# A change to a kernel

A Trainium2 kernel in Tile. Each change is traced through the code before it is run; then its result is given, and at the end why.

## The inputs

From the reference program:

~~~python
D_MODEL = 1024
BATCH = 1
SEQ = 512
DEPTH = 2
GRID_W = 64
CTX_LEN = 256
MIX_W = D_MODEL
DA_HEAD_DIM = 64
DA_W = MIX_W // 2
DA_HEADS = DA_W // (2 * DA_HEAD_DIM)
FN_W = MIX_W - DA_W
FN_GROUPS = 4
FN_GW = FN_W // FN_GROUPS
Q_BLOCK = 128
ROPE_THETA = 10000.0
ROPE_AXIS_DIM = DA_HEAD_DIM // 2
HY_FILTER_EMB = 33
HY_FILTER_HIDDEN = 64
HY_DECAY_TARGET = 1e-2
HY_FAST_DECAY = 0.3
HY_SLOW_DECAY = 1.5
FFN_HIDDEN = ((8 * D_MODEL // 3 + 127) // 128) * 128
N_MOD = 6
LN_EPS = 1e-5
F32 = jnp.float32
kernel_name = 'hybrid_diffattn_fnet_hyena_convffn_dit'
~~~

The reference program's inputs, by name, type and shape:

~~~text
x: float32 [1, 512, 1024]
c: float32 [1, 1024]
ctx: float32 [1, 256, 1024]
c_ctx: float32 [1024]
mod_w: float32 [2, 1024, 6144]
mod_b: float32 [2, 6144]
ln1_g: float32 [2, 1024]
ln1_b: float32 [2, 1024]
ln2_g: float32 [2, 1024]
ln2_b: float32 [2, 1024]
ffn_w_in: float32 [2, 1024, 5632]
ffn_conv_w: float32 [2, 3, 5632]
ffn_conv_b: float32 [2, 5632]
ffn_w_out: float32 [2, 2816, 1024]
da_w_in: float32 [1, 1024, 2048]
da_w_out: float32 [1, 1024, 1024]
da_lam_q1: float32 [1, 64]
da_lam_k1: float32 [1, 64]
da_lam_q2: float32 [1, 64]
da_lam_k2: float32 [1, 64]
da_subln_g: float32 [1, 128]
hy_w_in: float32 [1, 1024, 3072]
hy_conv_w: float32 [1, 3, 3072]
hy_conv_b: float32 [1, 3072]
hy_f_w1: float32 [1, 33, 64]
hy_f_b1: float32 [1, 64]
hy_f_w2: float32 [1, 64, 64]
hy_f_b2: float32 [1, 64]
hy_f_w3: float32 [1, 64, 64]
hy_f_b3: float32 [1, 64]
hy_f_freq: float32 [1, 64]
hy_f_w4: float32 [1, 64, 2048]
hy_d: float32 [1, 1024]
hy_w_out: float32 [1, 1024, 1024]
~~~

## The kernel

This version passes the check below. Parts that the changes do not touch are left out, as marked.

~~~python
import math
from contextlib import ExitStack
import numpy as np
import concourse.bass as bass
import concourse.tile as tile
from concourse import mybir
from concourse.masks import make_identity
F32 = mybir.dt.float32
F32R = mybir.dt.float32r
AF = mybir.ActivationFunctionType
ALU = mybir.AluOpType
AX = mybir.AxisListType
PSUM = bass.MemoryType.PSUM
DRAM = bass.MemoryType.DRAM
D = 1024
L = 512
LC = 256
KD = D // 128
FH = 2816
NF = FH // 128
NH = 4
EPS = 1e-5
ALPHA = 4.0**0.25
LAM0 = 0.2
POST = 0.8
TWO_PI = 2.0 * math.pi
MAGIC = 12582912.0
# ... lines 28 to 30 left out
def r12(a):
    u = np.ascontiguousarray(a, np.float32).view(np.uint32)
    u = (u + np.uint32(0x7FF) + ((u >> np.uint32(12)) & np.uint32(1))) & np.uint32(0xFFFFF000)
    return u.view(np.float32)
def parts(a):
    a = np.asarray(a, np.float64)
    hi = r12(a.astype(np.float32))
    lo = r12((a - hi.astype(np.float64)).astype(np.float32))
    return np.stack([hi, lo])
# ... lines 40 to 93 left out
def layouts(I):
    A = {}
# ... lines 96 to 140 left out
class Trunk:
    WB = 4
    EARLY = 2
    PROG = "fAhAAfAxAAxAAhmxfMfnnfffnffftctctctc"
    SPOTS = "s1rrrrrr"
    def __init__(self, tc, I, out, dbg=None):
        self.tc, self.nc, self.I, self.out, self.dbg = tc, tc.nc, I, out, dbg or {}
    def dump(self, name, ap):
        if name in self.dbg:
            self.nc.sync.dma_start(self.dbg[name], ap)
    def pool(self, name, bufs=1, **kw):
        return self.tc.tile_pool(name=name, bufs=bufs, reuse_waits="tile", **kw)
    def bank(self, tag, bufs, name, n=1):
        shape = [128, 512] if n == 1 else [128, n, 512]
        return self.ps.tile(shape, F32, tag=tag, bufs=bufs, name=name)
    def h_tiles(self, name):
        return tuple(
            Halves([self.H.tile([128, 4, L], F32R, tag=f"h{x}{i}", name=f"{name}{x}{i}") for i in range(2)])
            for x in "hl"
        )
    def raw(self, src, name):
        t = self.W.tile([128, 2048], F32, tag="raw", bufs=3, name=name)
        self.nc.sync.dma_start(t if len(src.shape) == 2 else t.rearrange("p (k d) -> p k d", k=2), src)
        return t
    def constant(self, pool, src, shape, name, **kw):
        ts = []
        for i in range(2):
            t = pool.tile(shape, F32R, name=f"{name}{i}", **kw)
            self.nc.gpsimd.dma_start(t, src[i])
            ts.append(t)
        return ts
    def sub(self, lo, src, hi, eng="dve"):
        e = self.nc.vector if eng == "dve" else self.nc.gpsimd
        e.tensor_tensor(lo, src, hi.bitcast(F32), op=ALU.subtract)
    def split(self, hi, lo, src, eng="dve"):
        self.nc.scalar.copy(hi, src)
        self.sub(lo, src, hi, eng)
    def wtile(self, tag, shape, name):
        n = self.turn.get(tag, 0)
        self.turn[tag] = n + 1
        n %= sum(b for _, b in self.rings)
        for pool, bufs in self.rings:
            if n < bufs:
                return pool.tile(shape, F32R, tag=tag, bufs=bufs, name=name)
            n -= bufs
    def wsplit(self, raw, name, take=(None, None)):
        hs, ls = [], []
        for i in range(2):
            h, l = ((take[i] or self.wtile)(f"w{x}", [128, 1024], f"{name}{x}{i}") for x in "hl")
            self.split(h, l, raw[:, i * 1024 : (i + 1) * 1024])
            hs.append(h)
            ls.append(l)
        return hs, ls
    def mm3(self, ps, lh, ll, rh, rl, first=True, last=True):
        mm = self.nc.tensor.matmul
        mm(ps, ll, rh, start=first, stop=False, skip_group_check=True)
        mm(ps, lh, rl, start=False, stop=False, skip_group_check=True)
        mm(ps, lh, rh, start=False, stop=last, skip_group_check=True)
    def proj(self, outs, w):
        hs, ls = w
        for k in range(KD):
            for ps, col, th, tl, cols in outs:
                o = (k % 4) * 256 + col * 128
                self.mm3(
                    ps, hs[k // 4][:, o : o + 128], ls[k // 4][:, o : o + 128], th[:, k, cols], tl[:, k, cols],
                    k == 0, k == KD - 1,
                )
    def tiny(self, tag, n):
        t = self.sm.tile([128, n], F32, tag=tag, bufs=2, name=tag)
        return [t[:, i : i + 1] for i in range(n)]
    def rstd(self, r, var, eps, scale=1.0):
        nc = self.nc
        nc.scalar.activation(r, var, AF.Sqrt, bias=eps, scale=scale)
        nc.vector.reciprocal(r, r)
    def mod_jobs(self, l, piece):
        nc = self.nc
        acc = self.cst.tile([128, D], F32, tag="acc", name=f"acc{l}{piece}")
        nc.gpsimd.memset(acc, 0.0)
        nc.sync.dma_start(acc[0:1], self.I["modb"][l : l + 1, piece * D : (piece + 1) * D])
        for k in range(0, KD, 2):
            w = self.raw(self.I["modw"][l, piece, k : k + 2].rearrange("k p d -> p k d"), f"mw{l}{piece}{k}")
            for i in range(2):
                c = self.cT[:, k + i, 0:1]
                nc.vector.scalar_tensor_tensor(acc, w[:, i * D : (i + 1) * D], c, acc, op0=ALU.mult, op1=ALU.add)
            yield
        for _ in range(2):
            yield
        if piece in (2, 5):
            g = self.cst.tile([128, D], F32, tag="gate", name=f"g{l}{piece}")
            for h in range(2):
                ps = self.spare(f"pmr{h}")
                hs = slice(h * 512, (h + 1) * 512)
                nc.tensor.matmul(ps, self.ones, acc[:, hs], start=True, stop=True)
                nc.scalar.copy(g[:, hs], ps)
            self.mods[l, piece, 0] = g
        else:
            ps = self.spare("pmf")
            for m in range(KD):
                nc.tensor.matmul(
                    ps[:, 2 * m : 2 * m + 2], acc[:, m * 128 : (m + 1) * 128], self.ones[:, 0:2], start=True,
                    stop=True, skip_group_check=True,
                )
            m = self.mod_tile(l, piece, 0)
            nc.vector.tensor_scalar(m, ps[:, 0:16:2], 1.0 if piece in (1, 4) else 0.0, None, op0=ALU.add)
            self.mods[l, piece, 0] = m
        yield
    def mod_queue(self, pieces):
        for l, piece in pieces:
            yield from self.mod_jobs(l, piece)
    def mod_step(self, n=1):
        for _ in range(n):
            next(self.modq, None)
    def mod(self, l, piece):
        while (l, piece, 0) not in self.mods:
            next(self.modq)
        return self.mods[l, piece, 0]
    def mod_tile(self, l, piece, s):
        return self.cst.tile([128, KD], F32, tag=f"mod{piece}{s}", name=f"mod{l}{piece}{s}")
    def ln_rows(self, l, which, scale):
        rows = []
        for i in range(2):
            t = self.rows.tile([128, D], F32, tag=f"row{i}", name=f"ln{l}{which}{i}")
            self.nc.sync.dma_start(t, self.I["ln"][l, 2 * which + i : 2 * which + i + 1].broadcast_to((128, D)))
            if scale != 1.0:
                self.nc.gpsimd.tensor_scalar(t, t, scale, 0.0, op0=ALU.mult, op1=ALU.add)
            rows.append(t)
        return rows
    def run(self):
        nc, tc, I = self.nc, self.tc, self.I
        with ExitStack() as es:
            enter = es.enter_context
            self.cst = enter(tc.tile_pool(name="cst", bufs=1))
            self.sm = enter(tc.tile_pool(name="sm", bufs=1))
            self.W = enter(tc.tile_pool(name="W", bufs=1))
            self.rings, self.turn = [(self.W, self.WB)], {}
            self.H = enter(tc.tile_pool(name="H", bufs=1))
            self.dr = enter(tc.tile_pool(name="dr", bufs=1, space=DRAM))
            self.mods = {}
            self.modq = self.mod_queue([(0, 2), (0, 4), (0, 3)])
            hp = enter_pool(self.pool("hc", side="right"))
            ch = hp.pool.tile([128, KD, LC], F32R, name="ch")
            cl = hp.pool.tile([128, KD, LC], F32R, name="cl")
            with tc.tile_pool(name="ps0", bufs=1, space=PSUM) as self.ps:
                fp = enter_pool(self.pool("filt", side="right"))
                self.setup()
                with self.pool("start") as sp:
                    th, tl = self.start(sp, fp.pool, ch, cl)
                fp.close()
            mp = enter_pool(self.pool("mT"))
            mT = mp.pool.tile([128, 8, L], F32, name="mT")
            with self.pool("ps1", space=PSUM) as self.ps:
                self.spare = lambda name: self.bank("pj", 2, name)
                with self.pool("att") as self.p:
                    fp = self.attention(th, tl, ch, cl, mT, hp)
                fp.close()
            wp = enter_pool(self.pool("W2", side="right"))
            self.rings.append((wp.pool, 1))
            xp = enter_pool(self.pool("X0", side="right"))
            xs = self.x_tiles(xp.pool, [I["x"][t * 128 : (t + 1) * 128] for t in range(4)], ALPHA)
            pp = enter_pool(self.pool("ps2", space=PSUM))
            self.ps = pp.pool
            self.spare = lambda name: self.bank("big", 4, name, 2)[:, 0]
            with self.pool("tmp1", 4) as self.tmp, self.pool("rows1") as self.rows:
                th, tl = self.h_tiles("f0")
                self.mixed(0, mT, I["dao"], xs, th, tl)
            mp.close()
            self.modq = self.mod_queue([(0, 5), (1, 1), (1, 0)])
            th, tl = self.ffn(0, xs, th, tl, "m1")
            xd = self.dr.tile([4, 128, D], F32, name="xd")
            for t in range(4):
                nc.sync.dma_start(xd[t], xs[t])
            xp.close()
            self.modq = self.mod_queue([(1, 2), (1, 4), (1, 3)])
            vp = enter_pool(self.pool("yx"))
            y = vp.pool.tile([128, KD, L], F32, name="yx")
            with self.pool("hy") as p:
                pp = self.hyena(p, th, tl, y, pp)
            pp.close()
            xp = enter_pool(self.pool("X1", side="right"))
            xs = self.x_tiles(xp.pool, [xd[t] for t in range(4)], 1.0)
            pp = enter_pool(self.pool("ps4", space=PSUM))
            self.ps = pp.pool
            self.spare = lambda name: self.bank("big", 4, name, 2)[:, 0]
            with self.pool("tmp2", 4) as self.tmp, self.pool("rows2") as self.rows:
                th, tl = self.h_tiles("f1")
                self.mixed(1, y, I["hyo"], xs, th, tl)
            vp.close()
            self.modq = self.mod_queue([(1, 5)])
            self.ffn(1, xs, th, tl, None)
            xp.close()
            pp.close()
            wp.close()
    def x_tiles(self, pool, srcs, scale):
        xs = []
        for t, s in enumerate(srcs):
            x = pool.tile([128, D], F32, tag=f"x{t}", name=f"x{t}")
            self.nc.sync.dma_start(x, s)
            if scale != 1.0:
                self.nc.gpsimd.tensor_scalar(x, x, scale, 0.0, op0=ALU.mult, op1=ALU.add)
            xs.append(x)
        return xs
    def setup(self):
        nc, I = self.nc, self.I
        c16 = self.sm.tile([16, 128], F32, name="c16")
        nc.sync.dma_start(c16, I["cc"])
        self.pp = self.cst.tile([128, I["pp"].shape[1]], F32, name="pp")
        nc.scalar.dma_start(self.pp, I["pp"])
        self.ident = self.cst.tile([128, 128], F32, name="ident")
        make_identity(nc, self.ident)
        self.ones = self.cst.tile([128, 128], F32, name="ones")
        nc.vector.memset(self.ones, 1.0)
        self.eps = self.cst.tile([128, 2], F32, name="eps")
        nc.vector.memset(self.eps[:, 0:1], EPS)
        nc.vector.memset(self.eps[:, 1:2], EPS * ALPHA * ALPHA)
        nc.scalar.activation(c16, c16, AF.Silu)
        ps = self.bank("po", 1, "pc")
        nc.tensor.transpose(ps[:, 0:16], c16, self.ident[0:16, 0:16])
        self.cT = self.cst.tile([128, KD, 2], F32, name="cT")
        nc.vector.tensor_copy(self.cT, ps[:, 0:16].rearrange("p (s k) -> p k s", s=2))
    def start(self, p, fp, ch, cl):
        nc, I = self.nc, self.I
        fh, fl = self.h_tiles("flt")
        xn, mw = [], {}
        def load_mods(piece, k, pool, tag, bufs, n):
            w = pool.tile([128, n, D], F32, tag=tag, bufs=bufs, name=f"mw0{piece}{k}")
            nc.sync.dma_start(w, I["modw"][0, piece, k : k + n].rearrange("k p d -> p k d"))
            for i in range(n):
                mw[piece, k + i] = w[:, i]
        def load_x(i):
            src, ntok = (I["ctx"], 0) if i == 0 else (I["x"], 256 * (i - 1))
            xn.append(p.tile([128, 2, D], F32, tag=f"xn{i}", name=f"xin{i}"))
            nc.sync.dma_start(xn[i], src[ntok : ntok + 256].rearrange("(t p) d -> p t d", p=128))
        def norm(i):
            for t in range(2):
                x = xn[i][:, t]
                st = self.sm.tile([128, 2, 8], F32, tag=f"st{t}", bufs=2, name=f"st{i}{t}")
                for s in range(2):
                    nc.vector.bn_stats(st[:, s, 0:6], x[:, s * 512 : (s + 1) * 512])
                mu, var, r = (st[:, 0, 6:7], st[:, 0, 7:8], st[:, 1, 6:7])
                nc.vector.bn_aggr(st[:, 0, 6:8], st[:, :, 0:6])
                self.rstd(r, var, self.eps[:, 0:1])
                nc.vector.tensor_scalar(x, x, mu, r, op0=ALU.subtract, op1=ALU.mult)
        def mods(piece):
            ps = self.bank("pm", 1, f"pm{piece}", 2)
            for k in range(KD):
                w = mw[piece, k]
                for h in range(2):
                    nc.tensor.matmul(
                        ps[0:2, h], self.cT[:, k], w[:, h * 512 : (h + 1) * 512], start=(k == 0), stop=(k == KD - 1)
                    )
                yield
            m2 = p.tile([2, 2, 512], F32, tag="m2", name=f"m2{piece}")
            nc.scalar.copy(m2, ps[0:2])
            pt = self.bank("po", 1, f"pmt{piece}")
            for m in range(KD):
                nc.tensor.transpose(
                    pt[:, 2 * m : 2 * m + 2], m2[:, m // 4, (m % 4) * 128 : (m % 4 + 1) * 128], self.ident[0:2, 0:2]
                )
            for s in range(2):
                m = self.mod_tile(0, piece, s)
                o = MODB0 + piece * 8
                nc.vector.tensor_tensor(m, pt[:, s:16:2], self.pp[:, o : o + 8], op=ALU.add)
                if piece == 1:
                    nc.vector.tensor_scalar(m, m, 1.0, None, op0=ALU.add)
                self.mods[0, piece, s] = m
        def step(g, n):
            for _ in range(n):
                next(g, None)
        m0, m1, f = mods(0), mods(1), self.filters(p, fp, fh, fl)
        head = self.filter_head(fp)
        th, tl = self.h_tiles("m0")
        def fill(i, hi, lo):
            for k in range(KD):
                ks = slice(k * 128, (k + 1) * 128)
                sc, sh = (self.mods[0, x, 1 - i][:, k : k + 1] for x in (1, 0))
                n = L if i else LC
                pt = self.bank("sc", 5, "pt")[:, 0:n]
                for t in range(n // 128):
                    nc.tensor.transpose(pt[:, t * 128 : (t + 1) * 128], xn[i + t // 2][:, t % 2, ks], self.ident)
                f = p.tile([128, n], F32, tag=f"f{i}", bufs=2, name=f"f{i}{k}")
                if i:
                    nc.scalar.activation(f, pt, AF.Identity, scale=sc, bias=sh)
                else:
                    nc.vector.tensor_scalar(f, pt, sc, sh, op0=ALU.mult, op1=ALU.add)
                self.split(hi[:, k, :], lo[:, k, :], f)
                yield
        fx, fc = fill(1, th, tl), fill(0, ch, cl)
        spots = iter(self.SPOTS)
        nx, nm, nn = iter(range(3)), iter(range(8)), iter(range(3))
        for op in self.PROG:
            if op == "A":
                i = next(nm)
                w = next(spots)
                pool, tag, bufs = (self.W, "raw", 3) if w == "r" else (fp, "spec1", 1) if w == "s" else (p, f"xn{w}", 1)
                load_mods(i // 4, 2 * (i % 4), pool, tag, bufs, 2)
            elif op == "x":
                load_x(next(nx))
            elif op == "n":
                norm(next(nn))
            elif op == "m":
                step(m0, 9)
            elif op == "M":
                step(m1, 9)
            elif op == "h":
                step(head, 1)
            elif op == "t":
                step(fx, 2)
            elif op == "c":
                step(fc, 2)
            else:
                step(f, 1)
        return th, tl
    def sine(self, p, ps, i, out):
        nc = self.nc
        ab = p.tile([128, 2, 256], F32, tag="ev", bufs=2, name=f"sa{i}")
        a, b = ab[:, 0], ab[:, 1]
        nc.vector.tensor_scalar(a, ps, self.fb[:, i : i + 1], self.fb[:, 3:4], op0=ALU.add, op1=ALU.mult)
        nc.vector.tensor_scalar(b, a, 1.0 / TWO_PI, MAGIC, op0=ALU.mult, op1=ALU.add)
        nc.vector.tensor_scalar(b, b, -MAGIC, None, op0=ALU.add)
        for c in (C1, C2, C3):
            nc.vector.scalar_tensor_tensor(a, b, -c, a, op0=ALU.mult, op1=ALU.add)
        nc.vector.tensor_scalar(a, a, 3.1415925, -3.1415925, op0=ALU.min, op1=ALU.max)
        nc.scalar.activation(out, a, AF.Sin)
    def filter_head(self, p):
        nc, I = self.nc, self.I
        z = p.tile([66, 256], F32, tag="h", bufs=4, name="z")
        nc.sync.dma_start(z, I["k_z"])
        fw = p.tile([128, 3, 128], F32, tag="h", bufs=4, name="fw")
        nc.sync.dma_start(fw, I["fw"])
        fb = p.tile([128, 4], F32, name="fb")
        nc.sync.dma_start(fb, I["fb"])
        self.fb = fb
        yield
        cur = z
        for i in range(3):
            ps = self.bank("po", 1, "pz")[:, 0:256]
            nc.tensor.matmul(ps, fw[0:66, 0] if i == 0 else fw[:, i], cur, start=True, stop=True)
            nx = p.tile([128, 256], F32, tag="h", bufs=4, name=f"hd{i}")
            self.sine(p, ps, i, nx)
            cur = nx
        hi = p.tile([128, 256], F32R, tag="h", bufs=4, name="hdh")
        nc.scalar.copy(hi, cur)
        self.sub(cur, cur, hi)
        self.hst = p.tile([128, 2, 256], F32R, name="hst")
# ... lines 485 to 489 left out
    def filters(self, sp, p, fh, fl):
        nc, I = self.nc, self.I
        raw = p.tile([128, 2048], F32, tag="spec0", name="w4")
# ... lines 493 to 495 left out
        for i, op in enumerate((ALU.add, ALU.subtract)):
            w = sp.tile([128, D], F32, tag=f"w4{i}", name=f"w4{i}")
# ... lines 498 to 503 left out
        for i in range(2):
            spec.append(p.tile([128, 2048], F32R, tag=f"spec{i}", name=f"spec{i}"))
            nc.gpsimd.dma_start(spec[i], I["k_spec"][i])
        self.kd = self.dr.tile([4, 4, 128, 2, 256], F32, name="kd")
        self.rn = self.cst.tile([128, KD, 2], F32, name="rn")
        def load(qt):
            decs.append(p.tile([128, 4, 1, 256], F32, tag="dec", bufs=2, name=f"dec{qt}"))
            nc.sync.dma_start(decs[qt], I["k_decay"][qt])
        def parts(qt):
            o = 4 * (qt % 2)
            return (x[:, o : o + 4, :].rearrange("p t (b c) -> p t b c", b=2) for x in (fh, fl))
        def times(qt):
# ... lines 516 to 518 left out
            nacc = p.tile([128, 256], F32, tag="nacc", bufs=2, name=f"nacc{qt}")
            naccs.append(nacc)
            hh, hl = parts(qt)
            for tt in range(4):
# ... lines 523 to 527 left out
                h = p.tile([128, 2, 256], F32, tag="h", bufs=4, name=f"h{qt}{tt}")
# ... lines 529 to 541 left out
        def spectra(qt):
            hh, hl = parts(qt)
            for s, (q, o) in enumerate(((0, 3), (2, 1))):
                k2 = [p.tile([128, 2, 256], F32, tag=f"k2{i}", bufs=2, name=f"k2{qt}{s}{i}") for i in range(2)]
                for r in range(2):
# ... lines 547 to 554 left out
                    ev = p.tile([128, 256], F32, tag="ev", bufs=2, name="ev")
# ... lines 556 to 580 left out
    def attention(self, th, tl, ch, cl, mT, hp):
        nc, I, p = self.nc, self.I, self.p
        rope = p.tile([128, 2, L], F32, name="rope")
        nc.scalar.dma_start(rope, I["k_rope"])
        lam = p.tile([128, 4, 64], F32, tag="rsw", name="lam")
        nc.scalar.dma_start(lam, I["lam"].broadcast_to((128, 256)))
        nc.vector.tensor_tensor(lam[:, 0:2], lam[:, 0:2], lam[:, 2:4], op=ALU.mult)
        ls = self.sm.tile([128, 2], F32, name="ls")
        nc.vector.tensor_reduce(ls, lam[:, 0:2], axis=AX.X, op=ALU.add)
        nc.scalar.activation(ls, ls, AF.Exp)
        nlam = self.sm.tile([128, 1], F32, name="nlam")
        nc.vector.tensor_tensor(nlam, ls[:, 1:2], ls[:, 0:1], op=ALU.subtract)
        nc.vector.tensor_scalar(nlam, nlam, -LAM0, None, op0=ALU.add)
        gp = self.sm.tile([128, 1], F32, name="gp")
# ... lines 595 to 602 left out
        def fillers():
# ... lines 604 to 610 left out
            ft = p.tile([128, 2, 2, 128], F32R, tag="rsw", name="fc")
# ... lines 612 to 620 left out
        for b in range(4 * NH):
            h, t = divmod(b, 4)
            if t == 0:
                Q, K = self.split_qk(h)
# ... lines 625 to 631 left out
            last = cur
            self.mod_step(1 + b % 2)
        next(fill, None)
        if later:
# ... lines 636 to 641 left out
    def roped(self, ps, out, name):
        nc = self.nc
        s = self.p.tile([128, L], F32, tag="rsw", name=name)
        nc.vector.stream_shuffle(s, ps, [(i + 16) % 32 for i in range(32)])
        nc.vector.tensor_tensor(out, ps, self.rope[:, 0], op=ALU.mult)
        nc.vector.tensor_tensor(s, s, self.rope[:, 1], op=ALU.mult)
        nc.vector.tensor_tensor(out, out, s, op=ALU.add)
    def project_qk(self, h, ch, cl, th, tl):
# ... lines 650 to 654 left out
        q = p.tile([128, L], F32, tag="qr", name=f"qr{h}")
        self.roped(ps, q, f"q{h}")
        yield
        kf = p.tile([128, LC + L], F32, tag="kf", name=f"kf{h}")
# ... lines 659 to 666 left out
    def project_tokens(self, which, pair, srcs):
# ... lines 668 to 673 left out
        else:
            oh, ol = (p.tile([128, n, 256], F32R, tag=f"v{x}", bufs=2, name=name + x) for x in "hl")
# ... lines 676 to 689 left out
    def split_qk(self, h):
        nc, p = self.nc, self.p
        qr, kf = self.qk[h]
        Q, K = [], []
        for s in range(2):
            a, b = slice(64 * s, 64 * s + 64), slice(64 - 64 * s, 128 - 64 * s)
            qh = p.tile([128, L], F32R, tag=f"qh{s}", name=f"qh{h}{s}")
            ql = p.tile([128, L], F32R, tag=f"ql{s}", name=f"ql{h}{s}")
# ... lines 698 to 701 left out
            ks = p.tile([128, LC + L], F32R, tag=f"ks{s}", name=f"ks{h}{s}")
# ... lines 703 to 706 left out
        self.sums = self.sm.tile([128, 4], F32, tag="sums", bufs=2, name=f"sums{h}")
        return Q, K
    def softmax(self, h, t, Q, K):
        nc, p = self.nc, self.p
        LK = LC + L
# ... lines 712 to 724 left out
        for s in range(2):
            e.append(p.tile([128, LK], F32, tag=f"e{s}", bufs=2 - s, name=f"e{s}"))
# ... lines 727 to 731 left out
    def values(self, h, t, blk, e, sums, mT):
        nc, p = self.nc, self.p
        NK = (LC + L) // 128
        if t % 2 == 0:
            self.pt = [p.tile([128, NK, 256], F32R, tag=f"pt{i}", name=f"pt{h}{t}{i}") for i in range(2)]
# ... lines 737 to 751 left out
        if t == 1:
            self.sq = p.tile([128, L], F32, tag="sq", name=f"sq{h}")
# ... lines 754 to 769 left out
    def scale_heads(self, h, sums, mT):
        nc = self.nc
        pr = self.bank("pj", 2, "pr")
        for t in range(4):
            nc.tensor.matmul(
                pr[:, t * 128 : (t + 1) * 128], sums[:, t : t + 1].broadcast_to((128, 128)), self.ident, start=True,
                stop=True, skip_group_check=True,
            )
        nc.vector.scalar_tensor_tensor(mT[:, h], pr, self.gp, mT[:, h], op0=ALU.mult, op1=ALU.mult)
    def fourier(self, pair, fx, fs, fc, mT):
        nc = self.nc
        ax = {}
        for g in range(2):
            pa = self.bank("pj", 2, "pa")
            for i in range(4):
                ns = slice(g * 128, (g + 1) * 128)
                self.mm3(pa, fx[0][:, i, ns], fx[1][:, i, ns], fs[0][:, i], fs[1][:, i], i == 0, i == 3)
            ax[g] = self.wtile("wl", [128, 2, L], f"ax{g}")
            self.split(ax[g][:, 0], ax[g][:, 1], pa)
        yield
        for g in range(2):
            f = mT[:, NH + 2 * pair + g]
            hi, lo = ax[g][:, 0], ax[g][:, 1]
            pr = self.bank("pj", 2, "pr")
            self.mm3(pr[:, 0:258], fc[0][:, 0], fc[1][:, 0], hi[:, 0:258], lo[:, 0:258])
            nc.scalar.copy(f[:, 0:257], pr[:, 0:257])
            pi = self.bank("pj", 2, "pi")
            self.mm3(pi[:, 0:256], fc[0][:, 1], fc[1][:, 1], hi[:, 256:512], lo[:, 256:512])
            nc.vector.tensor_tensor(f[:, 511:256:-1], f[:, 1:256], pi[:, 1:256], op=ALU.add)
            nc.vector.tensor_tensor(f[:, 1:256], f[:, 1:256], pi[:, 1:256], op=ALU.subtract)
        yield
    def ahead(self, srcs, name, th, tl):
        ws = [self.wsplit(self.raw(src, f"{name}{j}"), f"{name}{j}") for j, src in enumerate(srcs)]
        yield
        self.begun = [self.bank("big", 4, "pf", 2) for _ in srcs]
        for c, cols in enumerate((slice(0, 256), slice(256, 512))):
            for j, (w, ps) in enumerate(zip(ws, self.begun)):
                for i in range(2):
                    self.proj([(ps[:, i, cols], i, th, tl, cols)], w)
                if j == c == 0:
                    yield
        yield
    def out_stage(self, l, which, src, wsrc, xs, th, tl, tail, shared, spare, nxt):
        nc = self.nc
        final = nxt is None
        lng, lnb = self.ln_rows(l, which, 1.0 if final else ALPHA)
        n = 2 * wsrc.shape[0]
        gate = self.mod(l, 5 if which else 2)
        py = [self.bank("big", 4, f"py{t}", 2) for t in range(4)]
        ops = []
        def finish(t):
            self.norm_tile(l, which, t, py[t], xs[t], junk, lng, lnb, th, tl)
            if nxt and t % 2:
                next(nxt)
        order = range(n) if which or l else [4, 5, 6, 7, 0, 1, 2, 3]
        def accumulate(t, k):
            sh, sl, wh, wl = ops[k]
            ts = slice(t * 128, (t + 1) * 128)
            for i, (a, b) in enumerate(((sl, wh), (sh, wl), (sh, wh))):
                for h in range(2):
                    nc.tensor.matmul(
                        py[t][:, h], a[:, ts], b[:, h * 512 : (h + 1) * 512], start=(k == 0 and i == 0),
                        stop=(k == n - 1 and i == 2), skip_group_check=True,
                    )
        for i, k in enumerate(order):
            name = f"wo{l}{which}{k}"
            if i % 2 == 0:
                w = self.raw(wsrc[k // 2], name)
                for j in range(2):
                    ws = slice(j * D, (j + 1) * D)
                    nc.gpsimd.tensor_tensor(w[:, ws], w[:, ws], gate, op=ALU.mult)
                wh, wl = self.wsplit(w, name, [spare if i + j >= n - shared[0] else None for j in range(2)])
            if i >= n - shared[1]:
                s = spare("s", [128, 2, L], name + "s")
                sh, sl = s[:, 0], s[:, 1]
            else:
                sh, sl = (self.tmp.tile([128, L], F32R, tag=f"s{x}", bufs=3, name=f"s{x}") for x in "hl")
            self.split(sh, sl, src(k))
            ops.append((sh, sl, wh[i % 2], wl[i % 2]))
            if i < n - tail:
                for t in range(4):
                    accumulate(t, i)
            if which:
                self.mod_step(1)
        if nxt:
            next(nxt)
        junk = self.cst.tile([128, 2, 512], F32, tag="acc", name=f"junk{l}{which}")
        for t in range(4):
            for i in range(n - tail, n):
                accumulate(t, i)
            if t:
                finish(t - 1)
        finish(3)
    def norm_tile(self, l, which, t, py, x, junk, lng, lnb, th, tl):
        nc = self.nc
        final = th is None
        e = self.eps[:, 0:1] if final else self.eps[:, 1:2]
        name = f"{l}{which}{t}"
        y = self.tmp.tile([128, D], F32, tag="tmp0", bufs=2, name="y" + name)
        s1, m1, v1, r1, s2, m2, v2, r2 = self.tiny(f"sv{t % 2}{t // 2}", 8)
        xh, yh = (a.rearrange("p (a b) -> p a b", a=2) for a in (x, y))
        nc.vector.scalar_tensor_tensor(yh, py, 1.0, xh, op0=ALU.mult, op1=ALU.add, accum_out=s1)
        nc.vector.tensor_scalar(m1, s1, -1.0 / D, None, op0=ALU.mult)
        nc.scalar.activation(junk, yh, AF.Square, bias=m1, accum_out=v1)
        self.rstd(r1, v1, self.eps[:, 0:1], 1.0 / D)
        nc.vector.scalar_tensor_tensor(x, y, m1, lng, op0=ALU.add, op1=ALU.mult)
        nc.vector.scalar_tensor_tensor(
            x, x, r1, lnb, op0=ALU.mult, op1=ALU.add, **({} if final else {"accum_out": s2})
        )
        if final:
            nc.sync.dma_start(self.out[0, t * 128 : (t + 1) * 128], x)
            return
        nl, sc, sh = (l, 4, 3) if which == 0 else (l + 1, 1, 0)
        sc, sh = self.mod(nl, sc), self.mod(nl, sh)
        nc.vector.tensor_scalar(m2, s2, -1.0 / D, None, op0=ALU.mult)
        nc.scalar.activation(y, x, AF.Square, bias=m2, accum_out=v2)
        self.rstd(r2, v2, e, 1.0 / D)
        nc.vector.tensor_tensor(m2, m2, r2, op=ALU.mult)
        nc.scalar.activation(y, x, AF.Identity, scale=r2, bias=m2)
        pt = self.bank("big", 4, "pt", 2)
        for k in range(KD):
            nc.tensor.transpose(
                pt[:, k // 4, (k % 4) * 128 : (k % 4 + 1) * 128], y[:, k * 128 : (k + 1) * 128], self.ident
            )
        ts = slice(t * 128, (t + 1) * 128)
        f = self.tmp.tile([128, KD, 128], F32, tag="tmp1", bufs=2, name="f" + name)
        for k in range(KD):
            ps = pt[:, k // 4, (k % 4) * 128 : (k % 4 + 1) * 128]
            a, b = sc[:, k : k + 1], sh[:, k : k + 1]
            if k // 4:
                nc.vector.tensor_scalar(f[:, k], ps, a, b, op0=ALU.mult, op1=ALU.add)
            else:
                nc.scalar.activation(f[:, k], ps, AF.Identity, scale=a, bias=b)
        for a in (slice(0, 4), slice(4, 8)):
            self.split(th[:, a, ts], tl[:, a, ts], f[:, a])
    def mixed(self, l, m, wsrc, xs, th, tl):
        with self.pool(f"W3{l}") as pool:
            spare = lambda tag, shape, name, dt=F32R: pool.tile(shape, dt, tag="w3", bufs=7, name=name)
            g = self.ahead([self.I["ffi"][l, j] for j in range(self.EARLY)], f"wi{l}", th, tl)
            self.out_stage(l, 0, lambda k: m[:, k], wsrc, xs, th, tl, 4, (3, 1), spare, g)
    def conv(self, ps, col, out):
        nc = self.nc
        w = self.pp[:, col : col + 4]
        nc.scalar.activation(out, ps, AF.Identity, scale=w[:, 1:2], bias=w[:, 3:4])
        nc.vector.scalar_tensor_tensor(out[:, 1:], ps[:, : L - 1], w[:, 0:1], out[:, 1:], op0=ALU.mult, op1=ALU.add)
        nc.vector.scalar_tensor_tensor(
            out[:, : L - 1], ps[:, 1:], w[:, 2:3], out[:, : L - 1], op0=ALU.mult, op1=ALU.add
        )
    def ffn(self, l, xs, th, tl, nxt):
        nc, I = self.nc, self.I
        with self.pool(f"hid{l}") as hp, self.pool(f"tmpf{l}", 4) as self.tmp, self.pool(f"rowsf{l}") as self.rows:
            spare = lambda tag, shape, name, dt=F32R: hp.tile(shape, dt, tag="hid", bufs=NF // 2, name=name)
            hid = [spare("hid", [128, 2, L], f"hid{l}{j}", F32) for j in range(NF // 2)]
            for j in range(NF):
                if j < self.EARLY:
                    ps = self.begun[j]
                else:
                    w = self.wsplit(self.raw(I["ffi"][l, j], f"wi{l}{j}"), f"wi{l}{j}")
                    ps = self.bank("big", 4, "pf", 2)
                    for i in range(2):
                        self.proj([(ps[:, i], i, th, tl, slice(0, L))], w)
                u = self.tmp.tile([128, 2, L], F32, tag=f"tmp{j % 2}", bufs=2, name="u")
                for i in range(2):
                    self.conv(ps[:, i], FCV0 + (l * 2 * NF + i * NF + j) * 4, u[:, i])
                nc.scalar.activation(u[:, 0], u[:, 0], AF.Gelu)
                nc.gpsimd.tensor_tensor(hid[j // 2][:, j % 2], u[:, 0], u[:, 1], op=ALU.mult)
                if j >= 6:
                    self.mod_step(1 + j % 2 if l == 0 else 1)
            src = lambda k: hid[k // 2][:, k % 2]
            th, tl, g = None, None, None
            if nxt:
                th, tl = self.h_tiles(nxt)
                g = self.ahead([I["hyxv"][j] for j in range(2)], "wv", th, tl)
            self.out_stage(l, 1, src, I["ffo"][l], xs, th, tl, 5, (4, 2), spare, g)
            return th, tl
    def hyena(self, p, th, tl, y, pp):
        nc, I = self.nc, self.I
        fw = self.constant(p, I["k_fwd"], [128, 2048], "fw")
        iv = self.constant(p, I["k_inv"], [128, 8, 256], "iv")
        al = slice(0, L)
        def project(qt):
            v = p.tile([128, 2, L], F32, tag="v", bufs=2, name=f"v{qt}")
            pmh = p.tile([128, 4, 256], F32R, tag="pmh", name=f"pmh{qt}")
            pml = p.tile([128, 4, 256], F32R, tag="pml", name=f"pml{qt}")
            for jj in range(2):
                j = 2 * qt + jj
                if qt:
                    w = self.wsplit(self.raw(I["hyxv"][j], f"wv{j}"), f"wv{j}")
                    ps = [self.bank("px", 4, "px") for _ in range(2)]
                else:
                    ps = [self.begun[j][:, i] for i in range(2)]
                u = p.tile([128, L], F32, tag="u", name="u")
                for i in range(2):
                    if qt:
                        self.proj([(ps[i], i, th, tl, al)], w)
                    self.conv(ps[i], HCV0 + (8 * (i + 1) + j) * 4, v[:, jj] if i else u)
                    self.mod_step(1)
                nc.gpsimd.tensor_tensor(v[:, jj], v[:, jj], u, op=ALU.mult)
                f = p.tile([128, 2, 256], F32, tag="f", name="f")
                rev = v[:, jj, 511:255:-1]
                nc.vector.tensor_tensor(f[:, 0], v[:, jj, 0:256], rev, op=ALU.add)
                nc.vector.tensor_tensor(f[:, 1], v[:, jj, 0:256], rev, op=ALU.subtract)
                pt = self.bank("sp", 2, "pt", 2) if qt else self.bank("big", 4, "pt", 2)
                for i in range(4):
                    nc.tensor.transpose(
                        pt[:, 0, i * 128 : (i + 1) * 128], f[:, i // 2, (i % 2) * 128 : (i % 2 + 1) * 128], self.ident
                    )
                cs = slice(jj * 128, (jj + 1) * 128)
                self.split(pmh[:, :, cs], pml[:, :, cs], pt[:, 0].rearrange("p (a b) -> p a b", a=4))
            return v, pmh, pml
        def spectra(qt, v, pmh, pml):
            yh = p.tile([128, 8, 256], F32R, tag="yh", name=f"yh{qt}")
            yl = p.tile([128, 8, 256], F32R, tag="yl", name=f"yl{qt}")
            for q in range(4):
                kk = p.tile([128, 2, 256], F32, tag="kk", bufs=2, name="kk")
                nc.sync.dma_start(kk, self.kd[qt, q])
                ps = self.bank("sp", 2, "puw", 2)[:, :, 0:256]
                for uw in range(2):
                    pm = 2 * (uw ^ (q // 2))
                    for kt in range(2):
                        c0 = ((kt * 4 + q) * 2 + uw) * 128
                        self.mm3(
                            ps[:, uw], fw[0][:, c0 : c0 + 128], fw[1][:, c0 : c0 + 128], pmh[:, pm + kt],
                            pml[:, pm + kt], kt == 0, kt == 1,
                        )
                a = p.tile([128, 2, 256], F32, tag="ya", name="ya")
                b = p.tile([128, 2, 256], F32, tag="yb", name="yb")
                nc.vector.tensor_tensor(a, ps, kk[:, 0:1].broadcast_to((128, 2, 256)), op=ALU.mult)
                nc.vector.tensor_tensor(b, ps, kk[:, 1:2].broadcast_to((128, 2, 256)), op=ALU.mult)
                nc.gpsimd.tensor_tensor(a[:, 0], a[:, 0], b[:, 1], op=ALU.add)
                nc.gpsimd.tensor_tensor(a[:, 1], a[:, 1], b[:, 0], op=ALU.subtract)
                self.split(yh[:, 2 * q : 2 * q + 2], yl[:, 2 * q : 2 * q + 2], a)
            return qt, v, yh, yl
        def gates(qt):
            w = self.wsplit(self.raw(I["hyx0"][qt], f"wx{qt}"), f"wx{qt}")
            big = None if qt else self.bank("big", 4, "px", 2)
            for i in range(2):
                ps = self.bank("px", 4, "px") if qt else big[:, i]
                self.proj([(ps, i, th, tl, al)], w)
                self.conv(ps, HCV0 + (2 * qt + i) * 4, y[:, 2 * qt + i])
                self.mod_step(1)
        def invert(qt, v, yh, yl):
            for jj in range(2):
                j = 2 * qt + jj
                js = slice(jj * 128, (jj + 1) * 128)
                ps = self.bank("sp", 2, "psd", 2)
                for sd in range(2):
                    for q in range(4):
                        yi = 2 * q + ((q // 2) ^ sd)
                        self.mm3(
                            ps[:, sd, 0:256], yh[:, yi, js], yl[:, yi, js], iv[0][:, yi], iv[1][:, yi], q == 0, q == 3
                        )
                o = p.tile([128, L], F32, tag="o", name="o")
                sm = p.tile([128, 256], F32, tag="sm", name="sm")
                nc.scalar.mul(sm, ps[:, 0, 0:256], self.rn[:, j, 0:1])
                dd = ps[:, 1, 0:256]
                nc.vector.scalar_tensor_tensor(o[:, 0:256], dd, self.rn[:, j, 0:1], sm, op0=ALU.mult, op1=ALU.add)
                nc.vector.scalar_tensor_tensor(
                    o[:, 511:255:-1], dd, self.rn[:, j, 1:2], sm, op0=ALU.mult, op1=ALU.add
                )
                self.dump(f"yc{j}", o)
                dj = self.pp[:, HD0 + j : HD0 + j + 1]
                nc.vector.scalar_tensor_tensor(o, v[:, jj], dj, o, op0=ALU.mult, op1=ALU.add)
                nc.gpsimd.tensor_tensor(y[:, j], o, y[:, j], op=ALU.mult)
        last = None
        for qt in range(4):
            if qt == 0:
                gates(qt)
            part = project(qt)
            if last:
                invert(*last)
            else:
                pp.close()
                pp = enter_pool(self.pool("ps3", space=PSUM))
                self.ps = pp.pool
                self.spare = lambda name: self.bank("sp", 2, name, 2)[:, 0]
            last = spectra(qt, *part)
            if qt:
                gates(qt)
        invert(*last)
        return pp
class Halves:
    def __init__(self, tiles):
        self.tiles = tiles
    def __getitem__(self, at):
        p, k, *rest = at
        if isinstance(k, slice):
            return self.tiles[k.start // 4][(p, slice(None), *rest)]
        return self.tiles[k // 4][(p, k % 4, *rest)]
class enter_pool:
    def __init__(self, cm):
        self.cm = cm
        self.pool = cm.__enter__()
    def close(self):
        self.cm.__exit__(None, None, None)
def kernel(**inputs):
    import concourse.bacc as bacc
    from concourse.bass_utils import run_bass_kernel_spmd
    nc = bacc.Bacc("TRN2", target_bir_lowering=False, num_devices=1)
    arrays, aps = {}, {}
    given = layouts({k: np.asarray(v) for k, v in inputs.items()})
    for name, a in {**given, **shape_constants()}.items():
        arrays["in_" + name] = np.ascontiguousarray(a)
        aps[name] = nc.dram_tensor("in_" + name, a.shape, mybir.dt.from_np(a.dtype), kind="ExternalInput").ap()
    out = nc.dram_tensor("out", (1, L, D), F32, kind="ExternalOutput").ap()
    with tile.TileContext(nc) as tc:
        Trunk(tc, aps, out).run()
    return run_bass_kernel_spmd(nc, [arrays], core_ids=[0]).results[0]["out"]
~~~

## The check

Each version is built for the chip and then run in the instruction-level simulator with its race detector on. The run must end, and the outputs must be finite and agree with the reference within bounds. A version can fail by a data race, a semaphore race, a deadlock, NaN or inf, wrong values, a read of memory that it has not written, or a refusal by the build. The simulator fills memory that was never written with NaN and refuses most reads of bytes that still belong to an earlier tile. Tile gives a tile its slot at its first write; tiles of one tag take their slots in the order in which the code first writes them, while other ready work may be reordered; a deadlock over slots is found when the kernel is built. The race detector takes semaphore waits and drains, with what follows from them, as order. Queue order serves between TensorE's matmuls and transposes, except in the row-tile case below; on another engine it does not order a compute instruction's write after an earlier compute instruction's read, whatever the distance. It also counts as data races, when nothing orders them, two engines on one PSUM bank and 32-partition quadrant, reads included; two matmuls from different row tiles of one tiling mode into one bank and quadrant; and two Pool instructions in which different Q7 cores both read or both write the same 16 partitions, the cores being counted from each operand's start partition. A wait on an engine's compute instruction covers its earlier compute instructions. Most reads of SBUF or PSUM bytes last written under another tensor's name are refused, padding included.

## Change 1, to the kernel above

~~~diff
--- before.py
+++ after.py
@@ -304,13 +304,13 @@
                 th, tl = self.h_tiles("f0")
                 self.mixed(0, mT, I["dao"], xs, th, tl)
             mp.close()
-            self.modq = self.mod_queue([(0, 5), (1, 1), (1, 0)])
+            self.modq = self.mod_queue([(0, 5), (1, 1), (1, 0), (1, 4)])
             th, tl = self.ffn(0, xs, th, tl, "m1")
             xd = self.dr.tile([4, 128, D], F32, name="xd")
             for t in range(4):
                 nc.sync.dma_start(xd[t], xs[t])
             xp.close()
-            self.modq = self.mod_queue([(1, 2), (1, 4), (1, 3)])
+            self.modq = self.mod_queue([(1, 2), (1, 3)])
             vp = enter_pool(self.pool("yx"))
             y = vp.pool.tile([128, KD, L], F32, name="yx")
             with self.pool("hy") as p:
@@ -933,8 +933,9 @@
                     self.conv(ps[:, i], FCV0 + (l * 2 * NF + i * NF + j) * 4, u[:, i])
                 nc.scalar.activation(u[:, 0], u[:, 0], AF.Gelu)
                 nc.gpsimd.tensor_tensor(hid[j // 2][:, j % 2], u[:, 0], u[:, 1], op=ALU.mult)
-                if j >= 6:
+                if j >= 3:
                     self.mod_step(1 + j % 2 if l == 0 else 1)
+            self.mod_step(40)
             src = lambda k: hid[k // 2][:, k % 2]
             th, tl, g = None, None, None
             if nxt:
@@ -958,7 +959,7 @@
                     ps = [self.bank("px", 4, "px") for _ in range(2)]
                 else:
                     ps = [self.begun[j][:, i] for i in range(2)]
-                u = p.tile([128, L], F32, tag="u", name="u")
+                u = p.tile([128, L], F32, tag="u", bufs=2, name="u")
                 for i in range(2):
                     if qt:
                         self.proj([(ps[i], i, th, tl, al)], w)
~~~

### Trace

1. Hunks in order.
 - `run`, queue before `ffn(0)`: gains `(1, 4)`. Touches cst tags `acc` and `mod40`, `raw`, and one `big` bank pair through `self.spare`.
 - `run`, queue before hyena: loses `(1, 4)`, leaving `(1, 2), (1, 3)`.
 - `ffn`: `mod_step` starts at j = 3 instead of 6, in both layers.
 - `ffn`: a new `self.mod_step(40)` after the j loop.
 - `project` in hyena: `u` gets `bufs=2`, adding 2048 bytes per partition to pool `hy`.

2. How many steps does the first queue need? `mod_jobs` yields four times in the k loop, twice in `for _ in range(2)`, and once at the end: 7 per piece. Four pieces take 28. For l = 0, j = 3..21 has ten odd j (2 steps each) and nine even (1 each): 29 steps. The queue is emptied at j = 21, with `(1, 4)` using steps 22 to 28. `mod_step(40)` then meets an exhausted generator, and `next(self.modq, None)` returns without emitting anything.

3. Does `(1, 4)` overwrite a live `(0, 4)`? `mod_tile` gives both tag `mod40`, one slot. `norm_tile` reads `(0, 4)` when `which == 0`, l = 0, only inside `mixed(0, ...)`; its last reads are the ACT and DVE ops on `f[:, k]` at t = 3. All are traced before `ffn(0)`. The DVE write `nc.vector.tensor_scalar(m, ps[:, 0:16:2], ...)` is traced later, so Tile's slot release makes it wait for those readers. The key `(1, 4, 0)` is distinct in `self.mods`.

4. Is `(1, 4)` still intact in `mixed(1)`? Later pieces are (1,2), which writes `gate`; (1,3), which writes `mod30`; and (1,5), which writes `gate`. None uses `mod40`. The `1.0 if piece in (1, 4)` addend goes with the piece, not the time. The value read by `self.mod(nl, sc)` is therefore the right one.

5. Earlier start at j = 3: are gate and acc free? `(0, 5)` memsets `acc`, whose slot was last `junk00`, written by the Square activations of `mixed(0)`; these precede it in code. The gate copy at step 7 falls at j = 7 (steps 2, 3, 5, 6, 8 at j = 3..7), replacing `(0, 2)`, read only by the Pool multiplies of `mixed(0)`. In layer 1 there is one step per j, so `(1, 5)` ends at j = 9, and `(1, 2)` was last read in `mixed(1)`. The gate is ready before `out_stage` asks for it. Junk for `ffn` comes after the queue is empty.

6. Could the extra spare bank deadlock? `big` has 4 slots of two banks. `begun` pf0 and pf1 are consumed by `conv` at j = 0 and 1, before any mod step in the loop. Each pf is evacuated by its conv before `mod_step` runs, and `pmr0`, `pmr1`, `pmf` are each read by a copy or add in the same step. No code-order wait points forward. `raw` tiles are likewise consumed in their own step, before the next request.

7. Hyena steps: `gates(0)` gives 1-2, `project(0)` 3-6, then `pp.close()` and the switch to `sp`. The final step of (1,2) is 7, in `project(1)`, after the switch. (1,3) ends at 14, in `project(2)`, jj = 0, i = 1. Hyena offers 24 steps against 14, so both are present for `mixed(1)`. No spare call straddles the pool change.

8. `u` with two slots: ACT's Identity in `conv` fills all 512 columns before the two DVE updates and the Pool multiply `v*u`. Each slot is wholly written under its own name; reuse waits on the multiply.

9. Space in hyena, bytes per partition.
 - W: raw 24576, wh and wl 32768; W2 8192. Total 65536.
 - H 32768; yx 16384.
 - hy: fw 16384, iv 16384, v 8192, pmh/pml 8192, u 4096, f 2048, yh/yl 16384, kk 4096, ya/yb 4096, o 2048, sm 1024 = 82944.
 - Sum 197632. The Trainium skill on SBUF gives about 208 KiB usable, leaving about 15,200 for cst and sm.
 - cst: acc and gate 8192, ident and ones 1024, pp about 1900 (472 known columns), small ones about 450. sm: c16 512, the rest about 700. Around 12800.
 About 2 KiB remains. The exact width of `pp` and any sm tiles in softmax or values are left out. X0 was closed by `xp.close()`, so it does not count.

10. Forecast: the value moves are all covered. The riskiest new access is the early write of `mod40`, closed by the readers of `(0, 4)` all being traced in `mixed(0)`, ahead of `th, tl = self.ffn(0, xs, th, tl, "m1")`. The remaining doubt is the hyena space margin, which appears to hold. The version is expected to pass.

Verdict before the run: it passes the check (chance of passing: 90 in 100).

### Result

The version passed the check.

## Why change 1 passed

A near version deadlocked:

~~~text
DeadlockException: Deadlock detected!
Tile acc13_5385 (needed by I-5386, InstMemset from kernel.py::218) is waiting for a slot of tag 'acc' of pool 'cst' (bufs=1); all of that tag's slots are held by acc14_5097.
Tile pmf_5334 (needed by I-5335, InstMatmult from kernel.py::239) is waiting for a slot of tag 'big' of pool 'ps2' (bufs=4); all of that tag's slots are held by py0_5190, py1_5191, py2_5192, py3_5193.
Tile mw136_5496 (needed by I-5497, InstDMACopy from kernel.py::163) is waiting for a slot of tag 'raw' of pool 'W' (bufs=3); all of that tag's slots are held by mw130_5388, mw132_5420, mw134_5464.
[cut]
~~~

From that version to this one:

~~~diff
--- before.py
+++ after.py
@@ -305,5 +305,5 @@
                 self.mixed(0, mT, I["dao"], xs, th, tl)
             mp.close()
-            self.modq = self.mod_queue([(0, 5), (1, 1), (1, 0), (1, 4), (1, 3)])
+            self.modq = self.mod_queue([(0, 5), (1, 1), (1, 0), (1, 4)])
             th, tl = self.ffn(0, xs, th, tl, "m1")
             xd = self.dr.tile([4, 128, D], F32, name="xd")
@@ -311,5 +311,5 @@
                 nc.sync.dma_start(xd[t], xs[t])
             xp.close()
-            self.modq = self.mod_queue([(1, 2)])
+            self.modq = self.mod_queue([(1, 2), (1, 3)])
             vp = enter_pool(self.pool("yx"))
             y = vp.pool.tile([128, KD, L], F32, name="yx")
@@ -934,6 +934,7 @@
                 nc.scalar.activation(u[:, 0], u[:, 0], AF.Gelu)
                 nc.gpsimd.tensor_tensor(hid[j // 2][:, j % 2], u[:, 0], u[:, 1], op=ALU.mult)
-                if j >= 6:
+                if j >= 3:
                     self.mod_step(1 + j % 2 if l == 0 else 1)
+            self.mod_step(40)
             src = lambda k: hid[k // 2][:, k % 2]
             th, tl, g = None, None, None
@@ -959,5 +960,5 @@
                 else:
                     ps = [self.begun[j][:, i] for i in range(2)]
-                u = p.tile([128, L], F32, tag="u", name="u")
+                u = p.tile([128, L], F32, tag="u", bufs=2, name="u")
                 for i in range(2):
                     if qt:
~~~

The weak spot is `pmf` of the new piece `(1, 4)`. `out_stage` takes `py0` to `py3`, all four `big` slots of `ps2`, and then still calls `self.mod_step(1)` for each k.

Near version: five pieces need 35 steps, but `if j >= 6` gives 24. `pmf` of `(1, 4)` is step 28, at i = 3 in `out_stage`, so it waits for a `py` slot. `acc14` stays held for it. `acc13` cannot be memset, so the loads `mw130`, `mw132`, `mw134`, issued at i = 4 to 6, keep all three `raw` slots. `mw136` waits at i = 7, and the later output weights queue behind it on the same tag. The `py` sums need those weights, which closes the cycle. The message prints the three waits; the last link comes from the code.

Here the four pieces need 28 steps and `if j >= 3` gives 29, so the last `pmf` is requested at j = 21, before any `py`. `self.mod_step(40)` would drain any remainder and here finds none. The original three pieces needed 21 of 24 steps.

The deciding rule, from the code and the message: a slot request must not precede, in its tag's order, tiles that every holder of that tag's slots needs before it can be released. Four pieces with the old loop were not run.

On a chip. No chip run of this version is shown, and a pass in the simulator leaves that open.

The trace in hindsight. The forecast was right. Step 2 decided it: 28 steps needed, 29 given, with `(1, 4)` finishing at j = 21. The trace never named the real hazard: step 6 covered `pf` and the spare banks but not `py0` to `py3`, which hold every `big` slot while `out_stage` goes on stepping the queue. Step 10 therefore ranked the `mod40` overwrite as riskiest. Step 9 rested partly on the left-out width of `pp` and on rounded small tiles; the pass settles that hyena fits with the second `u` slot.

To carry over. When work is added to a generator stepped between other stages, count its steps against the calls made before a stage that takes all slots of a tag it needs, and follow which single-slot tiles and load slots the stalled step would keep.
